# A change to a kernel

A Trainium2 kernel in raw Bass. Each change is traced through the code before it is run; then its result is given, and at the end why.

## The inputs

From the reference program:

~~~python
D_MODEL = 1024
BATCH = 1
SEQ = 256
DEPTH = 2
ATTN_HEADS = 16
HEAD_DIM = 64
ATTN_WIDTH = ATTN_HEADS * HEAD_DIM
IDX_HEADS = 8
IDX_DIM = 64
IDX_SCALE = (IDX_HEADS ** -0.5) * (IDX_DIM ** -0.5)
TOPK_MAX = 256
Q_BLOCK = 128
ROPE_THETA = 10000.0
D_INNER = 2 * D_MODEL
SSM_HEAD_DIM = 64
SSM_HEADS = D_INNER // SSM_HEAD_DIM
SSM_GROUPS = 4
HEADS_PER_GROUP = SSM_HEADS // SSM_GROUPS
D_STATE = 128
SSM_CONV = 4
SSM_CHUNK = 256
XBC_WIDTH = D_INNER + 2 * SSM_GROUPS * D_STATE
D_FF = 2816
FFN_CONV = 3
EPS = 1e-6
SPLITS = (ATTN_WIDTH, ATTN_WIDTH, ATTN_WIDTH, IDX_HEADS * IDX_DIM, IDX_DIM, IDX_HEADS,
          D_INNER, XBC_WIDTH, SSM_HEADS, D_MODEL, D_MODEL)
IN_WIDTH = sum(SPLITS)
SPLIT_POINTS = tuple(int(v) for v in np.cumsum(SPLITS)[:-1])
MLA_HEADS = 8
MLA_NOPE = 64
MLA_ROPE = 32
MLA_QK = MLA_NOPE + MLA_ROPE
MLA_V = 64
MLA_Q_RANK = 384
MLA_KV_RANK = 256
ROPE_BASE = 10000.0
GLA_HEADS = 4
GLA_DK = 64
GLA_DV = 128
GLA_GATE_RANK = 16
GLA_TAU = 16.0
def setup_inputs(seed=0):
    out = dict(first_inputs(seed))
    for name, value in second_inputs(seed + 1).items():
        if name != "x":
            out[name + "_2"] = value
    return out
def setup_inputs(seed=0):
    import zlib
    import numpy as np
    out = dict(_drawn_inputs(seed))
    spreads = {}
    factors = {'q_norm_g': 6.884,
     'k_norm_g': 6.712,
     'ssm_conv_b': 8.0,
     'd_skip': 3.078,
     'ffn_conv_b': 8.0,
     'norm1_g_2': 3.066,
     'mla_q_norm_g_2': 8.0,
     'mla_kv_norm_g_2': 8.0,
     'mla_q_head_g_2': 8.0,
     'mla_k_head_g_2': 8.0,
     'gla_b_gate_2': 3.114,
     'gla_out_g_2': 6.472,
     's5_lam_re_2': 64.0,
     's5_lam_im_2': 24.192,
     's5_b_re_2': 33.864,
     's5_b_im_2': 34.128,
     's5_c_re_2': 34.016,
     's5_c_im_2': 34.672,
     's5_log_dt_2': 25.488,
     's5_b_glu_2': 62.724,
     'gate_b_2': 8.0,
     'norm2_g_2': 4.225}
    for name, (base, spread) in spreads.items():
        noise = np.random.default_rng([zlib.crc32(name.encode()), seed]).standard_normal(out[name].shape)
        drawn = base * np.exp(spread * noise) if base else spread * noise
        out[name] = __import__('jax').numpy.asarray(drawn.astype(out[name].dtype))
    for name, factor in factors.items():
        out[name] = (out[name] * factor).astype(out[name].dtype)
    return out
~~~

## The kernel

This version passes the check below. Parts that the changes do not touch are left out, as marked.

~~~python
from contextlib import ExitStack
import numpy as np
import concourse.bass as bass
from concourse import mybir
F32 = mybir.dt.float32
F32R = mybir.dt.float32r
I32 = mybir.dt.int32
ACT = mybir.ActivationFunctionType
ALU = mybir.AluOpType
T = 256
NEG = -1e30
GONE = -3e38
# ... lines 13 to 17 left out
TWO_PI_B = float(np.float32(0.0019340515136718750))
TWO_PI_C = float(2 * np.pi - 6.28125 - 0.0019340515136718750)
# ... lines 20 to 26 stand in the diff
    for l in range(2):
        for name, k in VECS:
            at[name, l] = n
# ... lines 30 to 37 stand in the diff
        at[name] = (n, k)
        n += k
    return at, n
def const_array():
    at, n = const_columns()
    c = np.zeros((128, n), np.float32)
    put = {}
    for name, (a, k) in at.items():
        put[name] = c[:, a:a + k]
    p = np.arange(128)[:, None]
    f = np.arange(256)[None, :]
    put["id"][:] = p == f[:, :128]
    put["same"][:] = p % 32 // 16 == f[:, :32] // 16
    put["ones"][:] = 1
    put["blk"][:] = p // 64 == f[:, :128] // 64
    for m in range(128):
        if m % 64 < 32:
# ... lines 55 to 72 stand in the diff
    put["eps"][:] = 1e-6
    return c
def pair_banks(segs):
    return [segs[i:i + 2] for i in range(0, len(segs), 2)]
def chunks(c0, n, m=128):
    return [[(c0 + m * i, m)] for i in range(n)]
# ... lines 79 to 86 left out
        self.kind, self.l, self.gi, self.units = kind, l, gi, units
        self.key = (kind, l, gi)
def split_group(kind, l, gi, name, KC, halves, src, cross=False):
    per = sum(m for segs in halves for _, m in segs)
    if KC * per <= SLOT:
        at, parts = 0, []
        for h, segs in enumerate(halves):
            m = sum(x for _, x in segs)
            parts.append((h, at, m))
            at += m
        return Group(kind, l, gi, [Unit((name, l, 0, KC, tuple(s for g in halves for s in g)), parts, src, "split")])
    units = []
    for k0 in range(0, KC, 8):
        for h, segs in enumerate(halves):
            units.append(Unit((name, l, k0, min(8, KC - k0), tuple(segs)), [(h, 0, sum(m for _, m in segs))], src,
                              "split"))
    return Group(kind, l, gi, units)
# ... lines 104 to 132 left out
def native_group(kind, l, gi, name, KC, halves, src, mode="native"):
    at, parts = 0, []
    for h, segs in enumerate(halves):
        m = sum(x for _, x in segs)
        parts.append((h, at, m))
        at += m
    return Group(kind, l, gi, [Unit((name, l, 0, KC, tuple(s for g in halves for s in g)), parts, src, mode)])
def stage_c(l):
    w = "w_in_2"
# ... lines 142 to 156 stand in the diff
    b = [groups_of("b%d" % i, l, "w_br_%s_2" % nm, 4, 0, 8, src)
# ... lines 158 to 164 stand in the diff
STAGES = [(stage_a, 0), (stage_b, 0), (stage_a, 1), (stage_b, 1), (stage_c, 0), (stage_d, 0), (stage_c, 1),
          (stage_d, 1)]
# ... lines 167 to 171 left out
        for st, (build, l) in enumerate(STAGES):
# ... lines 173 to 200 left out
        for st in range(8):
# ... lines 202 to 208 left out
class Sig:
    def __init__(self, sem):
        self.sem, self.at, self.n, self.counted = sem, {}, 0, False
    def inc(self, *key, by=1):
        self.n += by
        if key:
            assert self.counted == (key in self.at) and (not self.counted or self.at[key] == self.n), key
            self.at[key] = self.n
        return self.sem
    def __call__(self, *key):
        return (self.sem, self.at[key]) if self.counted else (self.sem, 1)
    def now(self):
        return self.sem, self.n
class Count:
    def then_inc(self, *a):
        return self
# ... lines 225 to 232 left out
    def wait_ge(self, *events):
        for sem, value in events:
            if self.seen.get(sem.name, 0) < value:
                self.eng.wait_ge(sem, value)
                self.seen[sem.name] = value
# ... lines 238 to 240 left out
        self.P, self.A, self.V, self.G = (sig(f"{name}_{e}") for e in ("tensor", "scalar", "vector", "gpsimd"))
# ... lines 242 to 252 left out
    "cuto": [81, 83],
}
# ... lines 255 to 262 stand in the diff
}
S5_TICKS = {stage_b: [5, 10, 15, 20, 24, 28, 32, 36] + turn_ticks(46, 25, 17, 25),
            stage_d: [3, 6, 10, 14, 18, 22, 26, 30] + turn_ticks(34, 25, 26, 25)}
def program(nc, io):
# ... lines 267 to 269 left out
    with ctx:
        def sb(name, shape, dt=F32):
            return ctx.enter_context(nc.sbuf_tensor(name, shape, dt))
# ... lines 273 to 278 left out
        COL, NCOL = vec_columns()
        CON, NCON = const_columns()
        XT = sb("XT", [128, 8, T])
# ... lines 282 to 288 stand in the diff
        nsc = sb("nsc", [128, 16])
        small_at = int(nc.sbuf_base)
        small = sb("small", [128, 1200])
        csr = nc.alloc_sbuf_tensor_at("csr", [128, T], F32R, offset=small_at + 4 * 400)
        picks = sb("picks", [128, 32], F32R)
        ring = sb("ring", [128, NSLOT, SLOT])
# ... lines 295 to 304 left out
        bank = [ctx.enter_context(nc.psum_tensor(f"bank{i}", [128, 512], F32)) for i in range(8)]
        def con(name, a=0, b=None, rows_=128):
            o, k = CON[name]
            return cst[0:rows_, o + a:o + (k if b is None else b)]
        def col(name, l, i=0, n=1, rows_=128):
            o = COL[name, l] + i
            return cols[0:rows_, o:o + n]
        def ar(off, *dims, p1=128):
            v = AR[0:p1, off:off + int(np.prod(dims))]
            if len(dims) == 2:
                v = v.rearrange("p (a b) -> p a b", b=dims[1])
            elif len(dims) == 3:
                v = v.rearrange("p (a b c) -> p a b c", b=dims[1], c=dims[2])
            return v
        def v2(ap, n=2):
            return ap.rearrange("p (a b) -> p a b", a=n)
        def flat(ap):
            return ap.rearrange("p a b -> p (a b)")
        def twice(ap):
            return ap.unsqueeze(1).to_broadcast([ap.shape[0], 2, ap.shape[1]])
# ... lines 325 to 333 left out
        a2, n2 = {}, 0
# ... lines 335 to 342 left out
        QH, KH = ar(a2["QH"], 8, T), ar(a2["KH"], 8, T)
# ... lines 344 to 347 left out
        SU, U = ar(a2["SU"], 4, T), ar(a2["U"], 16, 64)
        C0, KM = ar(a2["C0"], 2, 16, 16), ar(a2["C0"], 16, 32)
        CS, BS = ar(a2["CS"], 2, 16, 64), ar(a2["BS"], 2, 16, 64)
        TAB = ar(a2["TAB"], 2, 16, 64)
        PADB, TM = [ar(a2[n], 16, 128) for n in ("QH", "KH")], ar(a2["VV"], 16, 128)
        BT, PADC = [ar(a2[n], 16, 128) for n in ("BS", "GV")], [ar(a2[n], 16, 128) for n in ("BS", "KH")]
# ... lines 354 to 359 stand in the diff
        iw = lambda t, h: small[:, 64 + 8 * t + h:65 + 8 * t + h]
# ... lines 361 to 363 left out
        glr, wgate = small[0:16, 656:912], small[0:16, 912:1168]
        hg, hglu = small[:, 1168:1192], small[:, 1192:1196]
        s5c = lambda i: small[:, 400 + 16 * i:416 + 16 * i]
        LA, LB = Lane(sig, "lane_a", bank[2:4], [scr[:, 0, :], scr[:, 1, :]]), Lane(
            sig, "lane_b", bank[4:6], [scr[:, 2, :], scr[:, 3, :]])
        LC = Lane(sig, "lane_c", bank[6:8], [scr[:, 4, :], scr[:, 5, :], scr[:, 6, :]])
# ... lines 370 to 375 left out
        unit_done = sig("unit_done")
        hi_done, lo_vector, lo_gpsimd = sig("hi_done"), sig("lo_vector"), sig("lo_gpsimd")
        ev_scalar, ev_vector = sig("bank_scalar"), sig("bank_vector")
        sums_done, norm_scalar, norm_vector = sig("sums_done"), sig("norm_scalar"), sig("norm_vector")
        start_scalar, start_vector = sig("start_scalar"), sig("start_vector")
# ... lines 381 to 387 stand in the diff
            return lo_done(x) if x.split else unit_done(x.i)
# ... lines 389 to 399 left out
        for st, (build, l) in enumerate(STAGES):
# ... lines 401 to 434 left out
        def tensor_program(e):
            p = Prog(e)
            def mm(out, pairs, start=True, stop=True):
                for i, (a, b) in enumerate(pairs):
                    ins = e.matmul(out, a, b, start=(start and i == 0), stop=(stop and i == len(pairs) - 1))
                return ins
            def sums(c, tile, st, start):
                ins = mm(bank[4][:, 0:T], [(con("ones"), tile)], start=start, stop=(c == 7))
# ... lines 443 to 456 left out
            def attn(l, L, par):
# ... lines 458 to 476 left out
                for bi in (par, par + 2):
                    yield from rope_pe(L, l, bi, flat(Q[:, 2 * bi:2 * bi + 2, :]), flat(K[:, 2 * bi:2 * bi + 2, :]),
                                       con("blk"), con("perm"), 128)
                    for pr in (2 * bi, 2 * bi + 1):
                        before = pr - 1 if pr % 2 else par * 2 + 1 if bi > 1 else None
# ... lines 482 to 485 left out
            def rope_pe(L, l, bi, xq, xk, ones, perm, n):
                yield
                p.wait_ge(L.A("sq", l, bi))
                mm(L.b[0][0:n, :], [(ones, L.s[0][0:n, :])])
                mm(L.b[1][0:n, :], [(ones, L.s[1][0:n, :])]).then_inc(L.P.inc("ss", l, bi), 1)
                yield
                p.wait_ge(L.V("gain", l, bi))
                mm(L.b[0][0:n, :], [(perm, xq)])
                mm(L.b[1][0:n, :], [(perm, xk)]).then_inc(L.P.inc("turn", l, bi), 1)
                yield
            def pair_pe(L, l, pr, before, bi, q, k, v, v_ready):
                p.wait_ge(L.V("k", l, bi))
                if before is not None:
                    p.wait_ge(L.A("o", l, before))
                for hh in range(2):
                    h = 2 * pr + hh
                    for t in range(2):
                        c0, kw = 128 * t, 128 * (t + 1)
                        ins = mm(L.b[hh][:, c0:c0 + kw], [(q(h)[:, c0:c0 + 128], k(h)[:, 0:kw])])
                ins.then_inc(L.P.inc("qk", l, pr), 1)
                yield
                yield
                p.wait_ge(L.V("p", l, pr))
                for hh in range(2):
                    for j in range(3):
                        ins = e.transpose(L.b[hh][:, 128 * j:128 * j + 128], L.s[hh][:, 128 * j:128 * j + 128],
                                          con("id"))
                ins.then_inc(L.P.inc("pt", l, pr), 1)
                yield
                p.wait_ge(L.A("pt", l, pr), v_ready)
                for hh in range(2):
                    h, s = 2 * pr + hh, L.s[hh]
                    o = L.b[0][64 * hh:64 * hh + 64, :]
                    mm(o[:, 0:T], [(v(h, 0), s[:, 0:T])], stop=False)
                    ins = mm(o[:, 128:T], [(v(h, 1), s[:, T:384])], start=False)
                ins.then_inc(L.P.inc("pv", l, pr), 1)
                yield
# ... lines 523 to 592 left out
            def gla(l):
# ... lines 594 to 629 left out
                for h in range(5):
# ... lines 631 to 644 left out
                    if h:
                        p.wait_ge(L.A("osq", l, h - 1))
                        mm(L.b[(h - 1) % 2][:, T:512], [(con("ones"), L.s[(h - 1) % 2][:, 0:T])]).then_inc(
# ... lines 648 to 650 left out
            def norms(l):
                L = LB
                for X, n, key in ((CQ, 3, "cq"), (CKV, 2, "ckv")):
                    yield
                    p.wait_ge(L.A(key + "sq", l))
# ... lines 656 to 660 left out
            def heads(l, par):
                L = (LB, LA)[par]
# ... lines 663 to 675 stand in the diff
                    b = (LC.b, LA.b)[h]
                    for n in range(8):
                        ins = e.transpose(b[n // 4][:, 128 * (n % 4):128 * (n % 4) + 128], PADB[comp][:, 8 * h + n, :],
                                          con("id"))
                    ins.then_inc(L.P.inc("turned", l, comp, h), 1)
# ... lines 681 to 743 left out
            def empty(n):
                for i in range(n):
                    yield
# ... lines 747 to 774 left out
            def unit(x):
# ... lines 776 to 779 left out
                    p.wait_ge(lo_done(x))
                else:
# ... lines 782 to 788 stand in the diff
                    for h, at, m in x.parts:
                        o = b[0:m, h * T:h * T + T]
# ... lines 791 to 817 left out
            def opening(xs):
                hi, lo = SOURCE[xs[0].src]
# ... lines 820 to 826 stand in the diff
                        h, at, m = x.parts[0]
                        wh, wl = chunk3(half(WH, x), x), chunk3(half(WL, x), x)
                        o = bank[x.group.bank][0:m, h * T:h * T + T]
# ... lines 830 to 835 left out
                            ins.then_inc(unit_done.inc(x.i), 1)
            make = {"attn0": lambda l: attn(l, LA, 0), "attn1": lambda l: attn(l, LB, 1), "ssd": ssd, "dt": steps,
# ... lines 838 to 844 stand in the diff
                if g and g.kind == "res" and g.gi == 2 and g.stage < 7:
                    p.wait_ge(norm_vector("sq", g.stage + 1, 2))
                    sums(5, square_sum, g.stage + 1, start=True)
# ... lines 848 to 873 left out
        def scalar_program(e):
            p = Prog(e)
            table = [None, 0]
            def act(out, a, func, bias=None, scale=None, accum=None):
                need = act_set(func)
                if need is not None and need != table[0]:
                    table[0] = need
                    table[1] += 1
                    e.add_instruction(mybir.InstLoadActFuncSet(name=f"I-{4000000 + table[1]}", act_func_set_id=need,
                                                               ins=[], outs=[]))
                if func is None:
                    return None
                kw = {}
                if bias is not None:
                    kw["bias"] = bias
                if scale is not None:
                    kw["scale"] = scale
                if accum is not None:
                    kw["accum_out"] = accum
                return e.activation(out, a, func, **kw)
# ... lines 894 to 912 left out
                    act(square_tile(c), XT[:, c, :], ACT.Square).then_inc(norm_scalar.inc("sq", st, c), 1)
# ... lines 914 to 924 left out
            def evac(g, s):
                k, l, gi = g.key
                ps, st = bank[g.bank], g.stage
# ... lines 928 to 943 left out
                elif s == 0 and k == "xc":
                    for h in range(2):
                        c = 2 * gi + h
                        act(XC[:, c, :], ps[:, h * T:h * T + T], ACT.Identity, scale=col("ssm_conv_w", l, 72 + c),
                            bias=col("ssm_conv_b", l, c)).then_inc(ev_scalar.inc("conv", l, gi, h), 1)
# ... lines 949 to 969 left out
                elif k == "up":
                    t = scr[:, gi % 5, :]
                    if s == 0:
                        if gi >= 5:
                            p.wait_ge(ev_vector("fflo", l, gi - 5))
                        for h, c in enumerate((gi, 22 + gi)):
                            act(t[:, h * T:h * T + T], ps[:, h * T:h * T + T], ACT.Identity,
                                scale=col("ffn_conv_w", l, 88 + c), bias=col("ffn_conv_b", l, c)).then_inc(
# ... lines 978 to 981 left out
                    else:
                        p.wait_ge(ev_vector("ff", l, gi))
                        act(FFP[0][0][:, gi, :], t[:, 0:T], ACT.Copy).then_inc(ev_scalar.inc("ffhi", l, gi), 1)
                elif s == 0 and k == "cq":
                    if gi == 0:
                        ins = act(CQ[:, 0:2, :], v2(ps[:, :]), ACT.Copy)
                    else:
                        ins = act(CQ[:, 2, :], ps[:, 0:T], ACT.Copy)
                    ins.then_inc(ev_scalar.inc(k, l, gi, st), 1)
                elif s == 0 and k == "glr":
                    act(glr, ps[0:16, 0:T], ACT.Copy).then_inc(ev_scalar.inc(k, l, gi, st), 1)
# ... lines 993 to 1000 stand in the diff
                    if br == 0:
                        p.wait_ge(ev_vector("b1", l, gi, st))
                    if br == 2:
                        p.wait_ge(LA.P("pv", 4 + l, 3), LB.P("pv", 4 + l, 2))
                    for h in range(2):
                        c = 2 * gi + h
                        ins = act((G2 if br == 2 else GX)[:, c, :], ps[:, h * T:h * T + T], ACT.Tanh, scale=0.5,
                                  bias=hg[:, 8 * br + c:8 * br + c + 1])
                    ins.then_inc(ev_scalar.inc(k, l, gi, st), 1)
                elif s == 1 and k == "b2":
                    p.wait_ge(ev_vector("merge", l, gi))
                    c = slice(2 * gi, 2 * gi + 2)
                    act(HTH[:, c, :], MG[:, c, :], ACT.Copy).then_inc(ev_scalar.inc("mergehi", l, gi), 1)
                elif k == "glu":
                    if s == 0:
                        for h in range(2):
                            c = 2 * gi + h
                            ins = act(scr[:, 7 + gi, h * T:h * T + T], ps[:, h * T:h * T + T], ACT.Tanh, scale=0.5,
                                      bias=hglu[:, c:c + 1])
                        ins.then_inc(ev_scalar.inc(k, l, gi, st), 1)
                    elif s == 1:
                        p.wait_ge(ev_vector("gluout", l, gi))
                        c = slice(2 * gi, 2 * gi + 2)
                        act(GOH[:, c, :], GO[:, c, :], ACT.Copy, scale=0.25).then_inc(
# ... lines 1025 to 1033 left out
            def rope_act(L, m, bi, xq, xk, n, width, ready):
                p.wait_ge(*ready)
                act(L.s[0][0:n, :], xq, ACT.Square).then_inc(L.A.inc(), 1)
                act(L.s[1][0:n, :], xk, ACT.Square).then_inc(L.A.inc("sq", m, bi), 1)
                yield
                p.wait_ge(L.P("ss", m, bi))
                for i in range(2):
                    act(L.s[i][0:n, :], L.b[i][0:n, :], ACT.Ln, scale=1.0 / width,
                        bias=con("eps", rows_=n)).then_inc(L.A.inc(), 1)
                p.wait_ge(L.A.now())
                for i in range(2):
                    ins = act(L.s[i][0:n, :], L.s[i][0:n, :], ACT.Exp, scale=-0.5)
                ins.then_inc(L.A.inc("rs", m, bi), 1)
                yield
                yield
# ... lines 1049 to 1087 left out
            def ssd(l):
# ... lines 1089 to 1101 left out
                for g in range(4):
                    yield
                    yield
                    for j in range(4):
# ... lines 1106 to 1109 left out
                        for hh in range(2):
                            h, o, s = 2 * c + hh, hh * T, L.s[hh]
                            act(s[:, 0:T], L.b[0][:, o:o + T], ACT.Relu, scale=-1.0, bias=ncs[:, h:h + 1])
                            ins = act(s[:, T:384], L.b[0][:, o + 128:o + T], ACT.Relu, scale=-1.0,
                                      bias=ncs[:, 32 + h:33 + h])
# ... lines 1115 to 1146 left out
            def gla(l):
                L, st = LA, 4 + 2 * l
                p.wait_ge(L.P("gate", l))
                for c in range(2):
                    act(L.s[0][:, c * T:c * T + T], L.b[0][:, c * T:c * T + T], ACT.Identity,
                        bias=col("gla_b_gate_2", l, c)).then_inc(L.A.inc(), 1)
# ... lines 1153 to 1183 left out
                for j in range(2):
                    c = slice(2 * j, 2 * j + 2)
                    act(BRH[1][:, c, :], OG[:, c, :], ACT.Copy).then_inc(L.A.inc("oghi", l, j), 1)
                yield
            def norms(l):
                L = LB
                for X, n, key in ((CQ, 3, "cq"), (CKV, 2, "ckv")):
                    p.wait_ge(ev_scalar(key, l, 1 if n == 3 else 0, 4 + 2 * l))
                    if n == 2:
                        p.wait_ge(L.V("cq", l))
# ... lines 1194 to 1196 left out
                    ins.then_inc(L.A.inc(key + "sq", l), 1)
                    yield
                    p.wait_ge(L.P(key, l))
                    rsqrt(L.s[0][:, 0:T], L.b[0][:, 0:T], 128 * n, L.A, key + "rs", l)
                    yield
# ... lines 1202 to 1211 stand in the diff
                p.wait_ge(LA.A("o", 4 + l, 3), LB.A("o", 4 + l, 2))
                for j in range(2):
                    c = slice(2 * j, 2 * j + 2)
                    act(BRH[0][:, c, :], OA[:, c, :], ACT.Copy).then_inc(LB.A.inc("oahi", l, j), 1)
                yield
            def s5set(l):
# ... lines 1218 to 1220 left out
                act(step, col("s5_log_dt_2", l, 0, 16), ACT.Exp).then_inc(L.A.inc("step", l), 1)
# ... lines 1222 to 1230 left out
                act(cs, tm, ACT.Sin).then_inc(L.A.inc("cos", l), 1)
                for i in range(29):
                    yield
            def s5(l):
# ... lines 1235 to 1309 left out
                for j in range(2):
                    c = slice(2 * j, 2 * j + 2)
                    act(BRH[2][:, c, :], SU[:, c, :], ACT.Copy, scale=0.5).then_inc(L.A.inc("yshi", l, j), 1)
                yield
                yield
# ... lines 1315 to 1325 stand in the diff
            for j in range(1, 16, 2):
                e.dma_start(ar(1024 * j, 1024), io["wada"][0, j]).then_inc(ada_first[j].inc("in", by=16), 16)
# ... lines 1328 to 1337 left out
            for r in (slice(0, 32), slice(32, 64)):
                act(picks[r, :], con("id")[r, r], ACT.Copy).then_inc(start_scalar.inc(*(("pick",) if r.start else ())), 1)
# ... lines 1340 to 1361 left out
        def vector_program(e):
# ... lines 1363 to 1370 left out
            def residual(g, l):
                st, ps = g.stage, bank[g.bank]
# ... lines 1373 to 1436 left out
            def evac(g, s):
                k, l, gi = g.key
                ps, st = bank[g.bank], g.stage
# ... lines 1440 to 1466 left out
                elif s == 1 and k == "res" and st < 7:
                    p.wait_ge(norm_scalar("sq", st + 1, 2 * gi + 1))
# ... lines 1469 to 1471 left out
                    else:
                        p.wait_ge(norm_vector("sq", st + 1, gi - 1))
                        serial(e.tensor_tensor(square_sum, square_sum, t[:, 0:T], ALU.add), norm_vector)
                        ins = e.tensor_tensor(square_sum, square_sum, t[:, T:512], ALU.add)
                    ins.then_inc(norm_vector.inc("sq", st + 1, gi), 1)
                elif k == "up":
# ... lines 1478 to 1485 left out
                    else:
                        p.wait_ge(ev_scalar("ffhi", l, gi))
# ... lines 1488 to 1495 stand in the diff
                        ev_vector.inc(k, l, gi, st), 1)
                elif s == 0 and k in ("b0", "b2"):
                    d, m = (GX if k == "b0" else G2)[:, c2, :], MG[:, c2, :]
                    p.wait_ge(ev_scalar("g" + k[1], l, gi, st))
                    serial(e.scalar_tensor_tensor(d, d, 1.0, v2(ps[:, :]), ALU.add, ALU.mult), ev_vector, k, l, gi, st)
# ... lines 1501 to 1506 left out
                elif k == "glu":
                    if s == 0:
                        p.wait_ge(ev_scalar(k, l, gi, st), LC.V("ys", l, 1))
# ... lines 1510 to 1524 left out
            def rope_dve(L, m, bi, xq, xk, gq, gk, cosap, sinap, n):
                s, b = [t[0:n, :] for t in L.s], [t[0:n, :] for t in L.b]
                yield
                p.wait_ge(L.A("rs", m, bi))
                e.scalar_tensor_tensor(xq, xq, gq, s[0], ALU.mult, ALU.mult).then_inc(L.V.inc(), 1)
                e.scalar_tensor_tensor(xk, xk, gk, s[1], ALU.mult, ALU.mult).then_inc(L.V.inc("gain", m, bi), 1)
                yield
                p.wait_ge(L.P("turn", m, bi), L.V("gain", m, bi))
                for i, x in enumerate((xq, xk)):
                    e.tensor_tensor(v2(s[i]), v2(b[i]), twice(sinap), ALU.mult).then_inc(L.V.inc(), 1)
                    e.tensor_tensor(v2(x), v2(x), twice(cosap), ALU.mult).then_inc(L.V.inc(), 1)
                p.wait_ge(L.V.now())
                e.tensor_tensor(xq, xq, s[0], ALU.add).then_inc(L.V.inc("q", m, bi), 1)
                e.tensor_tensor(xk, xk, s[1], ALU.add).then_inc(L.V.inc("k", m, bi), 1)
                yield
# ... lines 1540 to 1573 left out
            def attn(l, L, par):
                kw, c0 = 128 * (par + 1), 128 * par
                cosa, sina = trig[:, 0, :], trig[:, 1, :]
# ... lines 1577 to 1601 left out
                serial(e.tensor_tensor(d, d, con("mask", 128, 256), ALU.add), L.V)
# ... lines 1603 to 1611 left out
                e.tensor_tensor(d, d, con("mask", 128, 256), ALU.min).then_inc(L.V.inc("mask", l), 1)
# ... lines 1613 to 1656 left out
                    e.tensor_tensor(cb[:, 0:128], b[:, 0:128], con("tri0", 0, 128), ALU.mult)
                    e.tensor_copy(cb[:, 128:256], b[:, 128:256])
                    e.tensor_tensor(cb[:, 256:384], b[:, 256:384], con("tri0", 0, 128), ALU.mult).then_inc(
                        L.V.inc("cb", l, g), 1)
# ... lines 1661 to 1707 left out
            def gla(l):
# ... lines 1709 to 1714 left out
                    ins = e.tensor_tensor_scan(BC[:, c, :], con("scan"), s[:, c * T:c * T + T], 0.0, ALU.mult, ALU.add)
# ... lines 1716 to 1764 left out
                for h in range(5):
                    if h:
                        i = h - 1
                        p.wait_ge(L.A("ors", l, i), ev_scalar("gr", l, i // 2, st))
                        serial(e.scalar_tensor_tensor(OG[:, i, :], OG[:, i, :], col("gla_out_g_2", l),
                                                      L.s[i % 2][:, 0:T], ALU.mult, ALU.mult), L.V)
# ... lines 1771 to 1773 left out
                for j in range(2):
                    c = slice(2 * j, 2 * j + 2)
                    p.wait_ge(L.A("oghi", l, j))
                    e.tensor_tensor(BRL[1][:, c, :], OG[:, c, :], BRH[1][:, c, :].bitcast(F32),
                                    ALU.subtract).then_inc(L.V.inc("oglo", l, j), 1)
                yield
            def norms(l):
                L = LB
                for X, n, key, g in ((CQ, 3, "cq", "mla_q_norm_g_2"), (CKV, 2, "ckv", "mla_kv_norm_g_2")):
                    yield
                    p.wait_ge(L.A(key + "rs", l))
                    for c in range(n):
                        ins = e.scalar_tensor_tensor(X[:, c, :], X[:, c, :], col(g, l, c), L.s[0][:, 0:T], ALU.mult,
                                                     ALU.mult)
                    ins.then_inc(L.V.inc(key, l), 1)
# ... lines 1789 to 1799 stand in the diff
                                        96 ** -0.5, 16 * par, [L.V("k", m, par + 2)])
            def cutm(l):
                for j in range(2):
                    c = slice(2 * j, 2 * j + 2)
                    p.wait_ge(LB.A("oahi", l, j))
                    e.tensor_tensor(BRL[0][:, c, :], OA[:, c, :], BRH[0][:, c, :].bitcast(F32),
                                    ALU.subtract).then_inc(LB.V.inc("oalo", l, j), 1)
# ... lines 1807 to 1815 left out
            def s5set(l):
# ... lines 1817 to 1868 left out
                for j in range(4):
                    gr, gi = CS[:, 0, :, 16 * j:16 * j + 16], CS[:, 1, :, 16 * j:16 * j + 16]
# ... lines 1871 to 1930 left out
                    serial(e.tensor_tensor(own, con("id")[96:128, 96:128].unsqueeze(1).to_broadcast([32, 16, 32]),
                                           dd[96:128, :].unsqueeze(2).to_broadcast([32, 16, 32]), ALU.mult), V)
# ... lines 1933 to 1944 left out
                    e.tensor_tensor(a1, a1, a2_, ALU.subtract).then_inc(V.inc("turned", l, h), 1)
# ... lines 1946 to 2018 left out
            def steps(l):
                yield
                src = v2(LC.b[0][:, 0:128])
                p.wait_ge(LC.P("dt", l), in_rows("in"))
                e.tensor_copy(v2(small[:, 64:80]), src[:, :, 0:8])
# ... lines 2024 to 2029 stand in the diff
                    ada_vec.inc("sum", l, j), 1)
                part = {15: 0, 23: 1, 47: 2}.get(j)
                if part is not None:
                    a, b = ((0, 16), (16, 24), (24, 48))[part]
                    p.wait_ge(in_cols("in"), ada_vec.now())
# ... lines 2035 to 2037 left out
                    else:
                        ins = e.scalar_tensor_tensor(nsc[:, 4 * part:4 * part + 8], mod[:, l, a + 8:a + 16], 1.0,
                                                     col("norm2_g" if part else "norm1_g", l, 0, 8), ALU.add, ALU.mult)
                    ins.then_inc(ada_vec.inc("part", l, part), 1)
            make = {"attn0": lambda l: attn(l, LA, 0), "attn1": lambda l: attn(l, LB, 1), "ssd": ssd, "dt": steps,
# ... lines 2043 to 2049 stand in the diff
            p.wait_ge(in_pos("in"), in_cst("in"))
            serial(e.tensor_copy(x, posi), start_vector)
            serial(e.tensor_scalar(x, x, con("invf"), None, ALU.mult), start_vector)
# ... lines 2053 to 2055 left out
            e.tensor_scalar(y, y, -1.0, float(np.pi / 2), ALU.mult, ALU.add).then_inc(start_vector.inc("half"), 1)
# ... lines 2057 to 2084 left out
        def gpsimd_program(e):
# ... lines 2086 to 2099 left out
            before = None
            for u in range(len(units)):
# ... lines 2102 to 2106 left out
                if u in ada_at:
# ... lines 2108 to 2111 left out
                    before = ada_at[u]
                    e.dma_start(adabuf, io["wada"][before[0], before[1]]).then_inc(ada_in.inc(*before, by=16), 16)
                for l in range(2):
                    at = u - plan.base[3 + 2 * l]
                    if at == 2:
                        p.wait_ge(h_ready(3 + 2 * l, 7))
                        e.dma_start(ar(a2["C0"], 512), io["s5"][l, 0]).then_inc(s5_in.inc(by=16), 16)
                        e.dma_start(ar(a2["U"], 512), io["s5"][l, 1]).then_inc(s5_in.inc(l, by=16), 16)
                        e.dma_start(wgate, io["wgate"][l]).then_inc(wgate_in.inc(l, by=16), 16)
                    if at == 10:
                        p.wait_ge(s5_in(l))
                        e.tensor_copy(BS[:, :, :, 48:64], ar(a2["U"], 2, 16, 16)).then_inc(S.inc(), 1)
# ... lines 2124 to 2127 left out
                    if at == 0:
                        p.wait_ge(h_ready(4 + 2 * l, 7))
                        e.memset(ar(a2["QH"], 2048), 0.0).then_inc(S.inc(), 1)
                        e.memset(ar(a2["KH"], 2048), 0.0).then_inc(S.inc(), 1)
                        e.memset(ar(a2["VV"], 2048), 0.0).then_inc(S.inc("zero", l), 1)
# ... lines 2133 to 2141 stand in the diff
                        e.memset(ar(a2["BS"], 2048), 0.0).then_inc(S.inc("padc", l), 1)
        posi = scr[:, 8, 0:T].bitcast(I32)
# ... lines 2144 to 2164 left out
S5_ORDER = [4 * c + r for r in range(4) for c in range(4)]
def pack_vec(name, a, k):
# ... lines 2167 to 2174 stand in the diff
    if name in ("s5_lam_re_2", "s5_lam_im_2", "s5_log_dt_2"):
        a = a[S5_ORDER]
    return np.ascontiguousarray(a.T)
def lay_out(x, blocks):
    at, n = vec_columns()
    cols = np.zeros((128, n), np.float32)
# ... lines 2181 to 2194 left out
    s5 = np.zeros((2, 2, 128, 2, 16, 16), np.float32)
# ... lines 2196 to 2201 left out
    s5 = s5.reshape(2, 2, 128, 512)
# ... lines 2203 to 2228 left out
~~~

## The check

Each version is built for the chip and then run in the instruction-level simulator with its race detector on. The run must end, and the outputs must be finite and agree with the reference within bounds. A version can fail by a data race, a semaphore race, a deadlock, NaN or inf, wrong values, a read of memory that it has not written, or a refusal by the build. The simulator fills memory that was never written with NaN and refuses most reads of bytes that still belong to an earlier tile.

## Change 1, to the kernel above

~~~diff
--- before.py
+++ after.py
@@ -20,7 +20,7 @@
 VECS = [("b_ada", 48), ("norm1_g", 8), ("q_norm_g", 1), ("k_norm_g", 1), ("ssm_conv_w", 96), ("ssm_conv_b", 24),
         ("d_skip", 16), ("ssm_norm_g", 16), ("norm2_g", 8), ("ffn_conv_w", 132), ("ffn_conv_b", 44),
         ("norm1_g_2", 8), ("mla_q_norm_g_2", 3), ("mla_kv_norm_g_2", 2), ("mla_q_head_g_2", 1),
-        ("mla_k_head_g_2", 1), ("gla_b_gate_2", 2), ("gla_out_g_2", 1), ("s5_lam_re_2", 16), ("s5_lam_im_2", 16),
+        ("mla_k_head_g_2", 2), ("gla_b_gate_2", 2), ("gla_out_g_2", 1), ("s5_lam_re_2", 16), ("s5_lam_im_2", 16),
         ("s5_log_dt_2", 16), ("s5_d_2", 4), ("s5_b_glu_2", 4), ("gate_b_2", 24), ("norm2_g_2", 8)]
 def vec_columns():
     at, n = {}, 0
@@ -30,8 +30,8 @@
             n += k
     at["c", 0] = n
     return at, n + 8
-CONSTS = [("id", 128), ("ones", 128), ("blk", 128), ("perm", 128), ("perm2", 128), ("tri0", 256),
-          ("mask", 256), ("cos2", 256), ("sin2", 256), ("scan", 256), ("invf", 1), ("eps", 1), ("same", 32)]
+CONSTS = [("id", 128), ("ones", 128), ("blk", 128), ("perm", 128), ("dup", 64), ("tri0", 256),
+          ("mask", 256), ("rot", 256), ("scan", 256), ("invf", 1), ("eps", 1), ("same", 32)]
 def const_columns():
     at, n = {}, 0
     for name, k in CONSTS:
@@ -55,18 +55,16 @@
             put["perm"][m + 32, m] = -1
         else:
             put["perm"][m - 32, m] = 1
-    for m in range(16):
-        put["perm2"][64 + m + 16, 64 + m] = -1
-        put["perm2"][64 + m, 64 + m + 16] = 1
+    put["dup"][64:128] = p[64:128] % 32 == f[:, :64] % 32
     put["tri0"][:] = p <= f
     put["mask"][:, 128:256] = np.where(f[:, :128] <= p, 0, NEG)
     inv2 = np.power(np.float32(10000.0), -np.arange(0, 32, 2, dtype=np.float32) / np.float32(32))
     ang = (np.arange(256, dtype=np.float32)[None, :] * inv2[:, None]).astype(np.float32)
-    put["cos2"][0:64] = 1
-    put["cos2"][64:80] = np.cos(ang)
-    put["cos2"][80:96] = np.cos(ang)
-    put["sin2"][64:80] = np.sin(ang)
-    put["sin2"][80:96] = np.sin(ang)
+    put["rot"][0:64] = 1
+    put["rot"][64:80] = np.cos(ang)
+    put["rot"][80:96] = np.cos(ang)
+    put["rot"][96:112] = -np.sin(ang)
+    put["rot"][112:128] = np.sin(ang)
     put["scan"][:] = f % 64 != 0
     inv1 = np.float32(1.0) / np.power(np.float32(10000.0), np.arange(0, 64, 2, dtype=np.float32) / np.float32(64))
     put["invf"][:, 0] = np.tile(inv1, 4)
@@ -142,15 +140,15 @@
     su = groups_of("su", l, w, 8, 2224, 4, "h")
     cq = groups_of("cq", l, w, 8, 0, 3, "h")
     ckv = groups_of("ckv", l, w, 8, 384, 2, "h")
-    pe = [split_group("pe", l, 0, w, 8, [[(576, 128)]], "h")]
+    pe = [split_group("pe", l, 0, w, 8, [[(576, 96), (656, 16), (640, 16)]], "h")]
     glr = [split_group("glr", l, 0, w, 8, [[(1696, 128)]], "h")]
     gq = groups_of("gq", l, w, 8, 672, 2, "h")
     gk = groups_of("gk", l, w, 8, 928, 2, "h")
     gv = [tokens_group("gv", l, j, w, [(k0, 4, [(1184 + 256 * j, 256)]) for k0 in (0, 4)], T) for j in range(2)]
     gr = groups_of("gr", l, w, 8, 1712, 4, "h")
-    uq = [native_group("q2", l, i, "mla_w_uq_2", 3, g, "cq") for i, g in enumerate(pair_banks(chunks(0, 8, 96)))]
-    uk = [native_group("k2", l, i, "mla_w_ukv_2", 2, g, "ckv")
-          for i, g in enumerate(pair_banks([[(128 * h, 64)] for h in range(8)]))]
+    uq = [native_group("q2", l, i, "mla_w_uq_2", 3, g, "cq") for i, g in enumerate(pair_banks(
+        [[(96 * h, 96), (96 * h + 80, 16), (96 * h + 64, 16)] for h in range(8)]))]
+    uk = [native_group("k2", l, i, "mla_w_ukv_2", 2, [[(256 * i, 64), (256 * i + 128, 64)]], "ckv") for i in range(4)]
     uv = [native_group("v2", l, j, "mla_w_ukv_2", 2, [[(128 * (4 * j + h) + 64, 64) for h in range(4)]], "ckv",
                        "native tokens") for j in range(2)]
     g = [groups_of("g%d" % i, l, w, 8, 2736 + 1024 * i, 8, "h") for i in range(3)]
@@ -158,7 +156,7 @@
          for i, (nm, src) in enumerate((("mla", "mla"), ("gla", "gla"), ("s5", "glu")))]
     glu = groups_of("glu", l, "s5_w_glu_2", 4, 0, 4, "s5")
     out = groups_of("res", l, "w_out_2", 8, 0, 8, "m2")
-    return (su + cq + ckv + glr + gq + gk + gv + gr + uq + pe + uk + uv + g[1] + b[1] + g[0] + glu + g[2] + b[0]
+    return (su + cq + ckv + glr + gq + gk + gv + gr + pe + uq + uk + uv + g[1] + b[1] + g[0] + glu + g[2] + b[0]
             + b[2] + out)
 def stage_d(l):
     return groups_of("ff", l, "w_ff1_2", 8, 0, 32, "h") + groups_of("res", l, "w_ff2_2", 32, 0, 8, "f2")
@@ -255,8 +253,9 @@
 C_TICKS = {
     "gla": [12, 16, 17, 18, 19, 21, 22, 23, 24, 25, 26, 27],
     "norms": [8, 9, 10, 11],
-    "heads0": [30, 31, 34, 35, 36, 39, 40, 42, 43, 44, 46, 48, 49, 50],
-    "heads1": [32, 33, 36, 37, 38, 41, 42, 44, 45, 46, 48, 50, 51, 52],
+    "key": [25, 27],
+    "heads0": [30, 31, 34, 35, 38, 40, 42, 43, 46, 48, 50, 51],
+    "heads1": [32, 33, 36, 37, 39, 41, 43, 44, 47, 49, 51, 52],
     "cutm": [55],
     "s5": [1, 2, 3, 5, 6, 7, 8, 9, 10, 11, 12, 13, 14, 15, 16, 17, 18, 19, 20, 21, 22, 23, 24, 25, 26, 27, 30, 32, 34,
            36, 38, 40],
@@ -282,7 +281,7 @@
         WH = sb("WH", [128, NHALF, SLOT], F32R)
         WL = sb("WL", [128, NHALF, SLOT], F32R)
         cst = sb("cst", [128, NCON])
-        cols = sb("cols", [128, NCOL + 32])
+        cols = sb("cols", [128, NCOL + 30])
         rows = sb("rows", [128, 128])
         trig = sb("trig", [128, 2, T])
         mod = sb("mod", [128, 2, 48])
@@ -354,6 +353,7 @@
         GO = ar(a2["CS"] + 1536, 4, T)
         GOH, GOL = over("goh", a2["CS"] + 2560, 4), over("gol", a2["CS"] + 3584, 4)
         trig_flat = trig[:, :, :].rearrange("p a b -> p (a b)")
+        MK, PE2 = ar(a2["free"], T)[64:128, :], ar(a2["free"], T)[0:32, :]
         MG, GX, G2 = ar(a2["MG"], 8, T), ar(a2["GX"], 8, T), ar(a2["QH"], 8, T)
         BRH = [over("oah", a2["VV"], 4), over("ogh", a2["KT"], 4), over("ysh", a2["C0"], 4)]
         BRL = [over("oal", a2["OA"], 4), over("ogl", a2["OG"], 4), over("ysl", a2["C0"] + 1024, 4)]
@@ -381,7 +381,8 @@
         out_done = sig("out_done")
         FREED_BY_VECTOR = {"xc", "ao", "so", "res", "up", "pe", "b0", "b1", "b2"}
         def bank_free(g):
-            return (ev_vector if g.kind in FREED_BY_VECTOR else ev_scalar)(*g.key, g.stage)
+            engines = [ev_vector, ev_scalar] if g.kind == "pe" else [ev_vector if g.kind in FREED_BY_VECTOR else ev_scalar]
+            return [s(*g.key, g.stage) for s in engines]
         def lo_done(x):
             return (lo_gpsimd if x.pool else lo_vector)(x.i)
         def raw_free(x):
@@ -663,13 +664,20 @@
                 m = 4 + l
                 p.wait_ge(LC.A("y5", l, 0))
                 for bi in (par, par + 2):
-                    yield from rope_pe(L, m, bi, ar(a2["QH"] + 512 * bi, 512, p1=96),
-                                       ar(a2["KH"] + 512 * bi, 512, p1=96), con("ones", 0, 96, rows_=96),
-                                       con("perm2", 0, 96, rows_=96), 96)
+                    yield
+                    p.wait_ge(L.A("sq", m, bi), L.V("pe2", m, bi))
+                    mm(L.b[0][:, :], [(con("ones", rows_=96), L.s[0][0:96, :])])
+                    mm(L.b[1][:, :], [(con("ones", rows_=96), L.s[1][0:96, :])]).then_inc(L.P.inc("ss", m, bi), 1)
+                    yield
                 for pr, before in ((par, None), (par + 2, par)):
-                    yield from pair_pe(L, m, pr, before, par + 2, lambda h: QH[0:96, h, :], lambda h: KH[0:96, h, :],
+                    yield from pair_pe(L, m, pr, before, par + 2, lambda h: QH[:, h, :], lambda h: KH[:, h, :],
                                        lambda h, t: VV2[:, t, 64 * h:64 * h + 64],
                                        ev_scalar("v2", l, 1, 4 + 2 * l))
+            def key(l):
+                p.wait_ge(ev_vector("pe", l, 0, 4 + 2 * l), LB.A("ckvrs", l))
+                mm(LB.b[0][64:128, 0:T], [(con("dup")[64:128, :], MK)]).then_inc(LB.P.inc("key", l), 1)
+                yield
+                yield
             def s5(l):
                 L = LC
                 def turned(comp, h):
@@ -782,7 +790,7 @@
                     wn = chunk3(raw(x), x)
                     p.wait_ge(weights_in[x.i % NSLOT](x.i))
                 if x.first and g.before:
-                    p.wait_ge(bank_free(g.before))
+                    p.wait_ge(*bank_free(g.before))
                 if x.mode == "split":
                     hi, lo = SOURCE[x.src]
                     k0, KC = x.block[2], g.units[-1].block[2] + g.units[-1].nk
@@ -820,7 +828,7 @@
                 for x in xs:
                     p.wait_ge(lo_done(x))
                     if x.first and x.group.before:
-                        p.wait_ge(bank_free(x.group.before))
+                        p.wait_ge(*bank_free(x.group.before))
                 for k in range(8):
                     p.wait_ge(chunk_ready(xs[0], k))
                     for x in xs:
@@ -838,7 +846,7 @@
                     "gate0": lambda l: gate(l, 0), "gate1": lambda l: gate(l, 1), "gate2": lambda l: gate(l, 2),
                     "gate3": lambda l: gate(l, 3), "cuto": lambda l: empty(2), "gla": gla, "norms": norms,
                     "heads0": lambda l: heads(l, 0), "heads1": lambda l: heads(l, 1), "cutm": lambda l: empty(1),
-                    "s5": s5, "s5set": lambda l: empty(33)}
+                    "key": key, "s5": s5, "s5set": lambda l: empty(33)}
             live = {}
             for u in range(len(units) + 1):
                 g = plan.ended.get(u - 3)
@@ -993,8 +1001,14 @@
                 elif s == 0 and k == "gr":
                     act(GR[:, 2 * gi:2 * gi + 2, :], v2(ps[:, :]), ACT.Silu).then_inc(ev_scalar.inc(k, l, gi, st), 1)
                 elif s == 0 and k in ("q2", "k2"):
-                    n, off = (96, a2["QH"]) if k == "q2" else (64, a2["KH"])
-                    act(ar(off + 512 * gi, 512, p1=n), ps[0:n, :], ACT.Copy).then_inc(ev_scalar.inc(k, l, gi, st), 1)
+                    if k == "q2":
+                        ins = act(ar(a2["QH"] + 512 * gi, 512), ps[:, :], ACT.Copy)
+                    else:
+                        for h in range(2):
+                            ins = act(KH[0:64, 2 * gi + h, :], ps[64 * h:64 * h + 64, 0:T], ACT.Copy)
+                    ins.then_inc(ev_scalar.inc(k, l, gi, st), 1)
+                elif s == 0 and k == "pe":
+                    act(PE2, ps[64:96, 0:T], ACT.Square).then_inc(ev_scalar.inc(k, l, gi, st), 1)
                 elif s == 0 and k in ("g0", "g1", "g2"):
                     br = int(k[1])
                     p.wait_ge(norm_vector("hg", l))
@@ -1202,10 +1216,19 @@
             def heads(l, par):
                 L, m, st = (LB, LA)[par], 4 + l, 4 + 2 * l
                 for bi in (par, par + 2):
-                    ready = [ev_scalar("q2", l, bi, st), ev_scalar("k2", l, bi, st), LB.G("pe", l)]
-                    ready += [L.V("oglo", l, 1) if par else L.V("ckv", l)] if bi == par else [L.V("k", m, par)]
-                    yield from rope_act(L, m, bi, ar(a2["QH"] + 512 * bi, 512, p1=96),
-                                        ar(a2["KH"] + 512 * bi, 512, p1=96), 96, 96, ready)
+                    p.wait_ge(ev_scalar("q2", l, bi, st), ev_scalar("k2", l, bi, st))
+                    p.wait_ge((L.V("oglo", l, 1) if par else L.V("ckv", l)) if bi == par else L.V("k", m, par))
+                    act(L.s[0][0:96, :], ar(a2["QH"] + 512 * bi, 512, p1=96), ACT.Square).then_inc(L.A.inc(), 1)
+                    act(L.s[1][0:64, :], ar(a2["KH"] + 512 * bi, 512, p1=64), ACT.Square).then_inc(
+                        L.A.inc("sq", m, bi), 1)
+                    yield
+                    p.wait_ge(L.P("ss", m, bi))
+                    for i in (1, 0):
+                        act(L.s[i], L.b[i][:, :], ACT.Ln, scale=1.0 / 96, bias=con("eps")).then_inc(L.A.inc(), 1)
+                    p.wait_ge(L.A.now())
+                    for i in (1, 0):
+                        act(L.s[i], L.s[i], ACT.Exp, scale=-0.5).then_inc(L.A.inc("rs", m, bi, i), 1)
+                    yield
                 for pr in (par, par + 2):
                     yield from pair_act(L, m, pr, OA[:, pr, :], 96 ** -0.5, 16 * par)
             def cutm(l):
@@ -1315,11 +1338,14 @@
             def steps(l):
                 yield
                 yield
+            def key(l):
+                yield
+                yield
             make = {"attn0": lambda l: attn(l, LA, 0), "attn1": lambda l: attn(l, LB, 1), "ssd": ssd, "dt": steps,
                     "gate0": lambda l: gate(l, 0), "gate1": lambda l: gate(l, 1), "gate2": lambda l: gate(l, 2),
                     "gate3": lambda l: gate(l, 3), "cuto": cuto, "gla": gla, "norms": norms,
                     "heads0": lambda l: heads(l, 0), "heads1": lambda l: heads(l, 1), "cutm": cutm, "s5": s5,
-                    "s5set": s5set}
+                    "key": key, "s5set": s5set}
             e.dma_start(cols[:, 0:NCOL], io["cols"]).then_inc(in_cols.inc("in", by=16), 16)
             e.dma_start(posi, io["pos"].partition_broadcast(128)).then_inc(in_pos.inc("in", by=16), 16)
             e.dma_start(silc, io["crow"].partition_broadcast(128)).then_inc(in_c.inc("in", by=16), 16)
@@ -1488,8 +1514,9 @@
                         e.tensor_tensor(FFP[0][1][:, gi, :], vv, FFP[0][0][:, gi, :].bitcast(F32),
                                         ALU.subtract).then_inc(ev_vector.inc("fflo", l, gi), 1)
                 elif s == 0 and k == "pe":
-                    p.wait_ge(LC.P("y5", l, 1))
-                    e.tensor_copy(KH[64:96, 0, :], ps[64:96, 0:T]).then_inc(ev_vector.inc(k, l, gi, st), 1)
+                    e.scalar_tensor_tensor(MK, ps[64:128, 0:T], col("mla_k_head_g_2", l, 1)[64:128, :],
+                                           con("rot")[64:128, :], ALU.mult, ALU.mult).then_inc(
+                                               ev_vector.inc(k, l, gi, st), 1)
                 elif s == 0 and k == "b1":
                     p.wait_ge(ev_scalar("g1", l, gi, st), LA.V("og", l, 3))
                     e.scalar_tensor_tensor(MG[:, c2, :], GX[:, c2, :], 1.0, v2(ps[:, :]), ALU.add, ALU.mult).then_inc(
@@ -1789,11 +1816,20 @@
                     yield
             def heads(l, par):
                 L, m = (LB, LA)[par], 4 + l
-                cosa, sina = con("cos2", rows_=96), con("sin2", rows_=96)
                 for bi in (par, par + 2):
-                    yield from rope_dve(L, m, bi, ar(a2["QH"] + 512 * bi, 512, p1=96),
-                                        ar(a2["KH"] + 512 * bi, 512, p1=96), col("mla_q_head_g_2", l, rows_=96),
-                                        col("mla_k_head_g_2", l, rows_=96), cosa, sina, 96)
+                    xq, xk = ar(a2["QH"] + 512 * bi, 512), ar(a2["KH"] + 512 * bi, 512)
+                    p.wait_ge(ev_scalar("pe", l, 0, 4 + 2 * l))
+                    e.tensor_copy(v2(L.s[1][64:96, :]), twice(PE2)).then_inc(L.V.inc("pe2", m, bi), 1)
+                    yield
+                    p.wait_ge(L.A("sq", m, bi))
+                    e.scalar_tensor_tensor(v2(xq), v2(xq), col("mla_q_head_g_2", l), twice(con("rot")), ALU.mult,
+                                           ALU.mult).then_inc(L.V.inc("turned", m, bi), 1)
+                    p.wait_ge(L.A("rs", m, bi, 1), LB.G("pe", l))
+                    e.scalar_tensor_tensor(xk, xk, col("mla_k_head_g_2", l), L.s[1], ALU.mult, ALU.mult).then_inc(
+                        L.V.inc(), 1)
+                    p.wait_ge(L.A("rs", m, bi, 0), L.V("turned", m, bi))
+                    e.tensor_tensor(xq, xq, L.s[0], ALU.mult).then_inc(L.V.inc("k", m, bi), 1)
+                    yield
                 for pr, before in ((par, None), (par + 2, par)):
                     yield from pair_dve(L, m, pr, before,
                                         lambda t: con("mask", 128, 256) if t == 0 else con("mask"),
@@ -2024,6 +2060,11 @@
                 e.tensor_tensor(v2(dt), src[:, :, 8:40], twice(rows[:, 32 * l:32 * l + 32]), ALU.add).then_inc(
                     ev_vector.inc("dt", l, 0, 2 * l), 1)
                 yield
+            def key(l):
+                yield
+                p.wait_ge(LB.P("key", l), LC.P("y5", l, 1))
+                e.tensor_copy(KH[64:128, 0, :], LB.b[0][64:128, 0:T]).then_inc(LB.V.inc("key", l), 1)
+                yield
             def ada(l, j, tile, ready):
                 p.wait_ge(ready, start_scalar("c"))
                 e.tensor_tensor_reduce(tile, tile, silc, 1.0, 0.0, ALU.mult, ALU.add, mod[:, l, j:j + 1]).then_inc(
@@ -2043,7 +2084,7 @@
                     "gate0": lambda l: gate(l, 0), "gate1": lambda l: gate(l, 1), "gate2": lambda l: gate(l, 2),
                     "gate3": lambda l: gate(l, 3), "cuto": cuto, "gla": gla, "norms": norms,
                     "heads0": lambda l: heads(l, 0), "heads1": lambda l: heads(l, 1), "cutm": cutm, "s5": s5,
-                    "s5set": s5set}
+                    "key": key, "s5set": s5set}
             e.memset(picks[64:128, :].bitcast(F32), 0.0)
             e.memset(csr[64:128, :].bitcast(F32), 0.0).then_inc(start_vector.inc("zero"), 1)
             x, y = scr[:, 4, 0:T], scr[:, 5, 0:T]
@@ -2133,9 +2174,9 @@
                         e.memset(AT.rearrange("p a b c -> p (a b c)"), 0.0).then_inc(LA.G.inc(), 1)
                         e.memset(SF.rearrange("p a b c -> p (a b c)"), 0.0).then_inc(LA.G.inc("zero", l), 1)
                     if at == 28:
-                        p.wait_ge(ev_vector("pe", l, 0, 4 + 2 * l))
-                        e.tensor_copy(KH[64:96, 1:8, :], KH[64:96, 0, :].unsqueeze(1).to_broadcast(
-                            [32, 7, T])).then_inc(LB.G.inc("pe", l), 1)
+                        p.wait_ge(LB.V("key", l))
+                        e.tensor_copy(KH[64:128, 1:8, :], KH[64:128, 0, :].unsqueeze(1).to_broadcast(
+                            [64, 7, T])).then_inc(LB.G.inc("pe", l), 1)
                         p.wait_ge(LB.G("pe", l))
                     if at == 12:
                         p.wait_ge(LC.P("in", l, 1))
@@ -2167,8 +2208,11 @@
     a = np.asarray(a)
     if name in ("q_norm_g", "k_norm_g"):
         return np.concatenate([a, a]).reshape(128, 1)
-    if name in ("mla_q_head_g_2", "mla_k_head_g_2"):
-        return np.concatenate([a, np.zeros(32, a.dtype)]).reshape(128, 1)
+    if name == "mla_q_head_g_2":
+        return np.concatenate([a, a[80:], a[64:80]]).reshape(128, 1)
+    if name == "mla_k_head_g_2":
+        return np.stack([np.concatenate([a[:64], np.ones(64, a.dtype)]),
+                         np.concatenate([np.zeros(64, a.dtype), a[64:], a[80:], a[64:80]])], axis=1)
     if name == "d_skip" or name == "s5_log_dt_2":
         a = np.repeat(a, 64)
     a = a.reshape(-1, 128)
~~~

### Trace

1. The hunks, in order.
- `VECS`: `mla_k_head_g_2` grows to 2 columns per layer, so `NCOL` grows by 2.
- `CONSTS` and `const_array`: `perm2`, `cos2`, `sin2` give way to `dup` (64 columns) and `rot` (256).
- `stage_c`: `pe` and `uq` halves become 128 wide; `uk` becomes one half of two 64-column segments; `pe` moves before `uq`.
- `C_TICKS`: new `key` at [25, 27]; `heads0/1` shrink to 12 ticks.
- `cols`: pad 32 becomes 30.
- `MK`, `PE2`: views at `a2["free"]`, partitions 64:128 and 0:32.
- `bank_free`: returns a list; `pe` needs both engines.
- Tensor: `heads` loses the `perm2` matmuls; new `key` matmul into `LB.b[0][64:128]`.
- Scalar: new `q2`/`k2`/`pe` evacuations; `heads` inlined.
- Vector: `pe` evacuation writes `MK`; `heads` inlined; `key` copies to `KH[64:128, 0, :]`.
- GpSimd: broadcast over 64 partitions, after `LB.V("key", l)`.
- `pack_vec`: new gain layouts.

2. Space. `cols` is `NCOL + 2 + 30`, unchanged. `cst` loses 128+256+256 and gains 64+256 columns. A `uq` unit is 3·256 = 768 elements. `a2["free"]` is defined in lines left out.

3. Arithmetic. Query rows are [nope 0:64, x1 64:80, x2 80:96, x2 96:112, x1 112:128]; the gain `[a, a[80:], a[64:80]]` matches. Times `rot` this gives x1c, x2c, −x2s, x1s. `pe` columns 576+64 = 640..672 are the rope key y, then 656 (y2), 640 (y1), so `MK` = y1c, y2c, −y2s, y1s with gain column 1. `dup` sums rows equal modulo 32: output m gets r1 = y1c − y2s for m%32 < 16, r2 = y2c + y1s otherwise, twice over. The dot product over rows 64:128 is (x1c − x2s)·r1 + (x2c + x1s)·r2, the rotated product. Gain column 0 is ones on 64:128, so no double gain. The key sum takes 64 squared rows plus `PE2` in rows 64:96, scale 1/96. The values agree.

4. Generator counts. Tensor `heads`: 2 yields per `bi`, 4 per pair, 4 + 8 = 12, equal to 12 ticks. Scalar and vector also yield twice per `bi`; `key` yields twice on all three engines. In the passing code `rope_pe` has 3 yields, 6 + 8 = 14, with 14 ticks, so the convention holds.

5. Two readers on the `pe` bank. Does the new scalar evacuation meet the vector one? Scalar reads `ps[64:96, 0:T]` in `act(PE2, ...)`; vector reads `ps[64:128, 0:T]` in the `scalar_tensor_tensor` into `MK`. Both are under `s == 0 and k == "pe"`, same bank, both in quadrant 64:96. Neither branch contains a `wait_ge`; the former `p.wait_ge(LC.P("y5", l, 1))` is gone as well. `bank_free` orders only the next writer after both. The Trainium skill, "PSUM — Partial Sum Buffer", states that any two different engines on one bank × quadrant collide, a ScalarE read against a VectorE read included. The heads of both `evac` functions are left out. In the passing code `glu` and `b0` order the engines inside the branch (`ev_scalar(k, l, gi, st)`), which the `pe` branches do not. On the printed lines the two reads are unordered in both layers.

6. `key` matmul into bank 4. The earlier users are `norms`: tensor writes `L.b[0]`, scalar reads it in `rsqrt(..., key + "rs", l)`. The wait `LB.A("ckvrs", l)` covers the last of those. `MK` is covered by `ev_vector("pe", ...)`. Operands both start at partition 64, K = 64, output at partition 64, fp32 SBUF into PSUM: legal. The vector copy waits on `LB.P("key", l)`, and on `LC.P("y5", l, 1)` for the `PADC` alias of `KH`.

7. Bank 4 reused by `heads0`. The "ss" matmul for `bi = 0` overwrites `LB.b[0]`; it waits on `L.V("pe2", m, 0)`. `LB.V` counts "key" (tick 27) before "pe2" (tick 30), both attached to vector instructions, so the count at "pe2" includes the copy. That closes it.

8. `L.s[1][64:96]` written by the "pe2" copy. Its only wait is `ev_scalar("pe", ...)`, which covers `PE2`.
- par 0, bi 0: `norms` shows only `L.s[0]` in printed lines; lines 1194 to 1196 are left out.
- par 1, bi 1: `LA.s[1]` was last read by vector in `gla` (`L.s[i % 2][:, 0:T]`, h = 3), same engine, with `serial` and later instructions between.
- bi 2 and 3: the previous reader is the vector `scalar_tensor_tensor(xk, xk, ..., L.s[1])`, and the earlier writer is the scalar `Exp`, waited for by `L.A("rs", m, bi, 1)`. No wait on `L.V` stands between that read and the copy, but the `xq` instruction lies between them. Within its own lane this is a same-engine write after read without a covering wait; it is a possible report, weaker than step 5.

9. Scalar chain in `heads`. `Square` for bi 2 waits on `L.V("k", m, 0)`, whose count includes the unnamed `xk` increment. `Ln` overwrites `L.s[i]` on all 128 rows after `L.P("ss")`, which follows both matmul reads. `Exp` waits on `L.A.now()`. The "ss" matmul of bi 2 overwrites banks read by `Ln` of bi 0; "sq" of bi 2 is later in the `L.A` count. Rows 96:128 of `L.s` are written by `Ln` before anything reads them, since `ones` is now [96, 128].

10. Vector writes to `xq` and `xk`. "turned" rewrites `xq` after `L.A("sq", m, bi)`, which counts both squares. `xk` covers rows 64:128, heads 2bi and 2bi+1, and waits on `LB.G("pe", l)`; for bi 0 it overwrites `KH[64:128, 0, :]`, the broadcast source, after the broadcast completed. `pair_pe` waits on `L.V("k", m, par + 2)`, later than every such write in its lane.

11. `k2` evacuation. `uk` for i = 0 takes columns 0:64 and 128:192, heads 0 and 1; i = 3 takes 768 and 896, heads 6 and 7. Scalar moves `ps[64:128]` to `KH[0:64, 2gi+1]`, starts 64 and 0; `PE2` moves 64:96 to 0:32 likewise. On a refusal for such a shift the Trainium skill does not say. The `MK` instruction has both SBUF inputs at partition 64. `q2` and `k2` overwrite the `PADB`/`PADC` aliases, and `q2` is now later than before while `k2` keeps its place.

12. Deadlock. `pe` is group 26 by count (2+2+1+1+1+1+2+2 = 12 groups precede it); that count is 12, not 26, and the unit number depends on `tokens_group` and `SLOT`, left out. Tick 25 against the end of `pe` cannot be fixed from the printed lines. GpSimd waits at `at == 28` for tick 27, and vector needs `LB.G("pe")` at tick 31, an acyclic order.

13. Weighing. The arithmetic, counts and SBUF hand-offs close. The unordered scalar and vector reads of the `pe` bank, quadrant 64:96, stand on the printed lines at stage 4, before `key` and `heads`; they rank first. The same-engine reuse of `L.s[1]` ranks second. A pass needs an ordering in the omitted `evac` heads or a detector that tolerates two PSUM readers, and the two-engine `bank_free` suggests both reads are meant to run freely. The forecast is a PSUM bank conflict reported as a data race.

Verdict before the run: it fails with a data race (chance of passing: 40 in 100).

### Result

The version failed with a data race.

~~~text
PsumBankConflict: PSUM bank conflict (core 0): Activation READ(bank0) and the earlier DVE READ(bank0) both use PSUM bank 0, partitions 64-95, and nothing orders them: the earlier instruction is DVE instruction #2058 and engine Activation is only synchronized with DVE instructions through #2057.
Prior Instruction I-22836 : DVE TensorScalarPtr wait:S[unit_done]>=395 out=[dt.float32@arena_set+1556224:[[24064, 64], [1, 256]]] in=[dt.float32@bank0_set+32768:[[512, 64], [1, 256]], dt.float32@cols_set+66969:[[1040, 64], [1, 1]], dt.float32@cst_set+105664:[[1634, 64], [1, 256]]] op0=AluOpType.mult reverse0=False op1=AluOpType.mult reverse1=False apply_transpose=False is_tensor_scalar_addr=False is_scalar_tensor_tensor=True is_tensor_tensor_scan=False negate_second_output=False  update:S[bank_vector]++1
Current Instruction I-27025 : ACT Activation wait:S[unit_done]>=395 out=[dt.float32@arena_set+16128:[[24064, 32], [1, 256]]] in=[dt.float32@bank0_set+32768:[[512, 32], [1, 256]], 0, 1, 0] func=ActivationFunctionType.Square  update:S[bank_scalar]++1
~~~

## Trying a fix

Step 5 found this fault. DVE #2058 is the `MK` read and the Activation `Square` is the `PE2` read; both wait only for `unit_done` 395 and share bank 0, partitions 64-95. One wait must order them; vector waiting on scalar follows `glu` and `b0`.

~~~diff
--- before.py
+++ after.py
@@ -1515,4 +1515,5 @@
                                         ALU.subtract).then_inc(ev_vector.inc("fflo", l, gi), 1)
                 elif s == 0 and k == "pe":
+                    p.wait_ge(ev_scalar(k, l, gi, st))
                     e.scalar_tensor_tensor(MK, ps[64:128, 0:T], col("mla_k_head_g_2", l, 1)[64:128, :],
                                            con("rot")[64:128, :], ALU.mult, ALU.mult).then_inc(
~~~

The vector read now starts after the scalar `Square` has completed, in both layers, and the increment waited for is attached to that `Square`. The scalar branch waits for nothing from vector, so no cycle shows on the printed lines. Space and counts stay the same. The remaining risk is a hidden second fault: the reuse of `L.s[1]` by the `pe2` copy, the arena range behind `MK` and `PE2`, or the left-out tick order. These weigh less than the cure. Chance of passing: 80 in 100.

The patched version passed the check.

The run confirms that the one wait removes the conflict in both layers and that no other report was hidden behind it; the patched version was not run on a chip. The patch cures the fault. It gives up the overlap of the two reads, which the bank does not allow. A wait on `ev_vector` before the scalar `Square` would be another place, untested. The two-engine `bank_free` was not tested alone.

## Why change 1 failed

The deciding rule is in the Trainium skill, "PSUM — Partial Sum Buffer": two different engines may not access one bank × 32-partition quadrant at once, a read against a read included. Before the change VectorE alone evacuated the `pe` group, so no such pair existed. A chip would be harmed too where the two reads overlap in time: by that page, overlapping reads raise `PSUM_COLLISION` (status 1004) and mostly return wrong data. The overlap on a chip was not run.

The trace in hindsight. Step 5 decided it; the message confirms that the left-out `evac` heads add no order between these two reads.

False words:
- Step 1, "`pe` and `uq` halves become 128 wide": the `pe` half was already 128 wide, `(576, 128)`; only its columns change.
- Step 5 quotes `ev_scalar(k, l, gi, st)` for "`glu` and `b0`"; `b0` waits on `ev_scalar("g" + k[1], l, gi, st)`, another group's evacuation.
- Step 8, "h = 3": `L.s[1]` is last read at i = 3, h = 4.
- Step 8, "No wait on `L.V` stands between that read and the copy": the wait on `L.V("turned", m, bi)` stands there, but its count precedes the `xk` instruction and does not cover that read.
- Step 12, "group 26": 12 groups precede `pe` by its own sum, so it is the 13th.

Steps 2, 8 and 12 rested on left-out lines. The reuse of `L.s[1]`, the second suspicion, is unchanged in the patched version and drew no report. That pass also settles tick 25 and the partition-shifting evacuations of step 11, for build and simulator only.

To carry over. When a change adds a second engine's evacuation of a matmul's PSUM bank, check that the two reads lie in different 32-partition quadrants or that one is ordered after the other's completion. A shared wait on the producer and a joint bank-free condition do not order them.
